# A change to a kernel

A Trainium2 kernel in raw Bass. Each change is traced through the code before it is run; then its result is given, and at the end why.

## The inputs

From the reference program:

~~~python
D_MODEL = 1024
BATCH = 1
SEQ = 256
DEPTH = 1
CHUNK = 64
Q_BLOCK = 128
EPS = 1e-6
D_ATTN = D_MODEL // 2
HEAD_DIM = 64
N_HEADS = D_ATTN // HEAD_DIM
N_IDX_HEADS = 4
IDX_DIM = 64
TOPK_MAX = 256
D_POOL = D_MODEL // 2
POOL_WINDOWS = (2, 4, 8, 16)
N_POOL_GROUPS = len(POOL_WINDOWS)
POOL_GROUP_DIM = D_POOL // N_POOL_GROUPS
N_BRANCH = 2
N_EXPERTS = 32
TOP_K_EXPERTS = 4
D_EXPERT = D_MODEL
SWIGLU_LIMIT = 7.0
SWIGLU_ALPHA = 1.702
_WIDTHS = (D_ATTN, D_ATTN, D_ATTN, N_IDX_HEADS * IDX_DIM, IDX_DIM, N_IDX_HEADS, D_POOL, N_BRANCH * D_MODEL)
D_IN_PROJ = sum(_WIDTHS)
SPLIT_OFFSETS = tuple(int(v) for v in np.cumsum(_WIDTHS)[:-1])
kernel_name = "hybrid_dsa_pool_moe_block"
_drawn_inputs = setup_inputs
def setup_inputs(seed: int = 0) -> dict:
    key = jax.random.key(seed)
    ks = jax.random.split(key, 20)
    f32 = jnp.float32
    nrm = lambda k, shape, s: jax.random.normal(k, shape, f32) * s
    return {
        "x": nrm(ks[0], (BATCH, SEQ, D_MODEL), 1.0),
        "attn_norm_g": 1.0 + nrm(ks[1], (DEPTH, D_MODEL), 0.05),
        "w_in": nrm(ks[2], (DEPTH, D_MODEL, D_IN_PROJ), D_MODEL ** -0.5),
        "q_norm_g": 1.0 + nrm(ks[3], (DEPTH, HEAD_DIM), 0.05),
        "k_norm_g": 1.0 + nrm(ks[4], (DEPTH, HEAD_DIM), 0.05),
        "pool_w": nrm(ks[5], (DEPTH, N_POOL_GROUPS, POOL_GROUP_DIM, POOL_GROUP_DIM), POOL_GROUP_DIM ** -0.5),
        "pool_b": nrm(ks[6], (DEPTH, D_POOL), 0.02),
        "pool_scale": 1.0 + nrm(ks[7], (DEPTH, D_POOL), 0.05),
        "w_branch_attn": nrm(ks[8], (DEPTH, D_ATTN, D_MODEL), D_ATTN ** -0.5),
        "w_branch_pool": nrm(ks[9], (DEPTH, D_POOL, D_MODEL), D_POOL ** -0.5),
        "w_out": nrm(ks[10], (DEPTH, D_MODEL, D_MODEL), D_MODEL ** -0.5),
        "ffn_norm_g": 1.0 + nrm(ks[11], (DEPTH, D_MODEL), 0.05),
        "router_w": nrm(ks[12], (DEPTH, D_MODEL, N_EXPERTS), D_MODEL ** -0.5),
        "router_b": nrm(ks[13], (DEPTH, N_EXPERTS), 0.01),
        "expert_w1": nrm(ks[14], (DEPTH, N_EXPERTS, D_MODEL, 2 * D_EXPERT), D_MODEL ** -0.5),
        "expert_b1": nrm(ks[15], (DEPTH, N_EXPERTS, 2 * D_EXPERT), 0.02),
        "expert_w2": nrm(ks[16], (DEPTH, N_EXPERTS, D_EXPERT, D_MODEL), D_EXPERT ** -0.5),
        "expert_b2": nrm(ks[17], (DEPTH, N_EXPERTS, D_MODEL), 0.02),
    }
def setup_inputs(seed=0):
    import zlib
    import numpy as np
    out = dict(_drawn_inputs(seed))
    spreads = {}
    factors = {'q_norm_g': 4.13, 'k_norm_g': 3.072, 'expert_b1': 5.503, 'expert_b2': 6.362}
    for name, (base, spread) in spreads.items():
        noise = np.random.default_rng([zlib.crc32(name.encode()), seed]).standard_normal(out[name].shape)
        drawn = base * np.exp(spread * noise) if base else spread * noise
        out[name] = __import__('jax').numpy.asarray(drawn.astype(out[name].dtype))
    for name, factor in factors.items():
        out[name] = (out[name] * factor).astype(out[name].dtype)
    return out
~~~

## The kernel

This version passes the check below. Parts that the changes do not touch are left out, as marked.

~~~python
from contextlib import ExitStack
import concourse.bass as bass
from concourse import mybir
F32 = mybir.dt.float32
I32 = mybir.dt.int32
ALU = mybir.AluOpType
ACT = mybir.ActivationFunctionType
AX_X = mybir.AxisListType.X
P = 128
BANK = 512
EPS = 1e-6
CHUNK = 64
# ... lines 13 to 20 left out
SLOTS = 64
FIRST_SLOTS = 64
def block_kernel(nc, x, attn_norm_g, w_in, q_norm_g, k_norm_g, pool_w, pool_b, pool_scale,
                 w_branch_attn, w_branch_pool, w_out, ffn_norm_g, router_w, router_b,
                 expert_w1, expert_b1, expert_w2, expert_b2, out):
    _, T, D = x.shape
    HD = q_norm_g.shape[1]
    DA = w_branch_attn.shape[1]
    H = DA // HD
    G = len(POOL_WINDOWS)
    E = router_w.shape[2]
    FE = expert_w2.shape[2]
    IH, ID = 4, 64
    TT = T // P
    KD = D // P
# ... lines 36 to 43 left out
    COL_U = COL_IW + IH
    COL_G = COL_U + DA
    W_IDX = COL_U - COL_IQ
    assert T == 2 * P and D == 1024 and DA == BANK and HD == 64 and FE == D and E == 32
    assert P % CHUNK == 0 and 2 * CHUNK == P and TOPK == CHUNK
    (B_IDX, B_K, B_Q, B_V, B_U, B_G0) = range(6)
    B_WA, B_WP, B_WO = B_G0 + 4, B_G0 + 5, B_G0 + 6
# ... lines 51 to 55 left out
    W1_ROWS, W2_ROWS = CHUNK_N // (2 * FE), CHUNK_N // D
    W1_CHUNKS, W2_CHUNKS = KD // W1_ROWS, KD // W2_ROWS
    CHUNKS = E * (W1_CHUNKS + W2_CHUNKS)
    SLOT_ORDER = (5, 4, 6, 7, 0, 1, 2, 3, 8, EXTRA, 9)
    BLOCK_PLACE = (9, 5, 6, 7, 0, 8)
# ... lines 61 to 67 stand in the diff
        def sem(name):
            return ctx.enter_context(nc.semaphore(name))
        ring = sb("ring", [P, RING, CHUNK_N])
        def scratch(slot, at, size):
            flat = ring[:, :, :].rearrange("p s n -> p (s n)")
            base = S0 * CHUNK_N + slot * 2048 + at
            return flat[:, base:base + size]
        hT = scratch(0, 0, KD * T).rearrange("p (k t) -> p k t", k=KD)
        kn = scratch(1, 0, TT * DA).rearrange("p (a n) -> p a n", a=TT)
        qn = scratch(1, 1024, TT * DA).rearrange("p (a n) -> p a n", a=TT)
        attnT = scratch(1, 1024, KA * T).rearrange("p (k t) -> p k t", k=KA)
        qT = scratch(2, 0, KA * T).rearrange("p (k t) -> p k t", k=KA)
        kT = scratch(2, 1024, KA * T).rearrange("p (k t) -> p k t", k=KA)
        gatesT = scratch(3, 0, 2 * KD * T).rearrange("p (k t) -> p k t", k=2 * KD)
        probs = scratch(5, 0, H * KEYS_ALL).rearrange("p (h n) -> p h n", h=H)
        probsT = scratch(6, 1024, H * KEYS_ALL)
        iqT = scratch(6, 1024, 2 * T).rearrange("p (b t) -> p b t", b=2)
        ikT = scratch(6, 1536, T)
        relu = scratch(6, 1792, IH * KEYS_ALL).rearrange("p (h n) -> p h n", h=IH)
        score = scratch(7, 1280, KEYS_ALL)
        iwT = score[0:IH, 0:T]
        xs = sb("xs", [P, TT, D])
        xn = sb("xn", [P, TT, D])
        work = sb("work", [P, 9, BANK])
        squares, diffT, pooledT, v = (work[:, 0], work[:, 1:3], work[:, 3:5], work[:, 5:7])
        diffT = diffT.rearrange("p a (b t) -> p (a b) t", b=2)
        pooledT = pooledT.rearrange("p a (b t) -> p (a b) t", b=2)
        uT = xn[:, 0, :].rearrange("p (g t) -> p g t", g=G)
        sumT = xn[:, 1, :].rearrange("p (g t) -> p g t", g=G)
        mergedT = xn[:, :, :].rearrange("p a (k t) -> p (a k) t", t=T)
        x1T = work[:, 1:5].rearrange("p a (b t) -> p a b t", b=4)
# ... lines 99 to 112 stand in the diff
        ident = sb("ident", [P, P])
        ones = sb("ones", [P, P])
        before = sb("before", [P, P])
        slot_id = sb("slot_id", [P, 2 * SLOTS])
# ... lines 117 to 119 left out
        unselected = work[:, 3, 0:KEYS_ALL]
        inv_row = put[:, :, :].rearrange("p a n -> p (a n)")
        gain_rows = pick[0:8, :, :].rearrange("p a n -> p (a n)")
        vec_rows = putT[0:10, 0:P]
        vecs = sb("vecs", [P, 34])
        V_G1, V_PB, V_PS, V_QK, V_G2, V_G2W = 0, 8, 12, 16, 18, 26
        pool_wsb = work[:, 8].rearrange("p (g d) -> p g d", g=G)
# ... lines 127 to 142 left out
        weightT = rw[:, :, :].rearrange("p k n -> p (k n)")
        place = sb("place", [P, TT, E])
        most = sb("most", [1, 8])
        most_i = sb("most_i", [1, 8], I32)
# ... lines 147 to 153 stand in the diff
        block_in = [sem(f"block_in{i}") for i in range(N_BLOCKS)]
        b2_in = sem("b2_in")
        chunk_in = [sem(f"chunk_in{i}") for i in range(RING + 1)]
        HALVES, COLUMNS = ((0, 2, 0, D), (2, 4, 0, D)), ((0, 4, 0, BANK), (0, 2, BANK, D), (2, 4, BANK, D))
        TAIL = {(E - 2, 1): HALVES, (E - 1, 0): HALVES, (E - 1, 1): COLUMNS}
        tail_parts = [(e, c, i) for (e, c), parts in TAIL.items() for i in range(len(parts))]
        part_in = [sem(f"part_in{i}") for i in range(len(tail_parts))]
        def tail_in(e, c, i):
            return part_in[tail_parts.index((e, c, i))]
        chunk_used, half_used = sem("chunk_used"), sem("half_used")
        first_gathered, first_hT = sem("first_gathered"), sem("first_hT")
        names = """gain_in idx_late consts inv_ok ident_ok vec_row_ok vec_ps vec_ok x_ss x_rms x_inv inv_diag inv_ps inv_row xT_ps hT_dve hT_act
            idx_ps ik_sb iw_ps idx_sb iw_sb k_ps q_ps kq_sq kq_ss kq_rms kq_norm dots_ps relu_ok mask_ok v_ps v_sb kT_ps kT_sb qT_ps qT_sb logit_ps masked negmax prob_ok uT_ps uT_sb
            gate_ps gate_in gate_sb prob_share probT_ps probT_sb attn_ps attnT_sb diff_ok
            pooled_ps pooled_sb branch_ps merge_ok out_ps x1_ok x1_rms
            x1T_ps x1T_act x1T_dve rw_ok groups_ps groups_sb logits2_ps rt_top rt_exp rt_ok weight_ok weightT_sb first_pick place_ps
            most_ok result_dve result_act stored bias_ok""".split()
        s = {n: sem(n) for n in names}
        dve_step, act_step, pool_step = sem("dve_step"), sem("act_step"), sem("pool_step")
        pick_ok, gathered, hTe_ok, gemm1, gate_ok, sig_ok, half_ok, glu_ok = (
            sem(n) for n in "pick_ok gathered hTe_ok gemm1 gate_ok sig_ok half_ok glu_ok".split())
        put_ok, put_ps, put_sb, actT_ps, actT_sb, gemm2, out_ok, lin_ok, rows_ok, rowsT_ps = (
            sem(n) for n in "put_ok put_ps put_sb actT_ps actT_sb gemm2 out_ok lin_ok rows_ok rowsT_ps".split())
        acc_done = sem("acc_done")
        f_w, f_pick, f_ps, f_hT, f_g1, f_gate, f_sig, f_lin, f_half, f_glu, f_actT, f_actTs, f_g2, f_out, f_ids, f_rows, f_rowsT = (
            sem("f_" + n) for n in "w pick ps hT g1 gate sig lin half glu actT actTs g2 out ids rows rowsT".split())
        block = ctx.enter_context(nc.Block())
        class Chain:
            def __init__(self, eng, step):
                self.eng, self.step, self.n = eng, step, 0
            def link(self, ins):
                self.n += 1
                ins.then_inc(self.step, 1)
                self.eng.wait_ge(self.step, self.n)
        def at_block(i):
            return ring[:, BLOCK_PLACE[i % POSITIONS], :]
        def block_w(i, width, rows=KD):
            return at_block(i)[:, 0:rows * width].rearrange("p (k n) -> p k n", k=rows)
# ... lines 192 to 209 left out
        PROB_AT = {u: BANK * j + P * i for j, job in enumerate(PROB_JOBS) for i, u in enumerate(job)}
# ... lines 211 to 213 left out
        def w2_chunk(e, c):
            at = (e + 1) * (W1_CHUNKS + W2_CHUNKS) - W2_CHUNKS
# ... lines 216 to 221 left out
        APART = [w2_chunk(e, 0) // 2 for e in range(2 * TURN - 1, E - 2, TURN)]
        SLOT, LANDED, LANDED_AT, counts = [], [], [], [0] * (RING + 1)
        for n in range(CHUNKS):
            if n in PAIRED:
                two = PAIRS[(n - PAIRED.start) // 2 % len(PAIRS)]
                at = n % 2 if n // 2 in APART else 0
# ... lines 228 to 255 left out
        def w1_dram(e, c):
            rows = W1_ROWS * P
            return expert_w1[0][bass.ds(e, 1), c * rows:(c + 1) * rows, :].rearrange("a (p k) n -> p (a k n)", p=P)
        def w2_dram(e, c):
            rows = W2_ROWS * P
            return expert_w2[0][bass.ds(e, 1), c * rows:(c + 1) * rows, :].rearrange("a (p k) n -> p (a k n)", p=P)
        def w1_wide(e, b):
            rows = 2 * W1_ROWS * P
# ... lines 264 to 266 left out
        def every(ap, step, j):
            at = j // step * step * P
# ... lines 269 to 278 left out
        def gather_first(pe, tt, half, blocks=range(4)):
# ... lines 280 to 291 left out
        def up_bias(pe, first=True):
            for q in range(4):
                dst = (ps_gate, ps_lin)[q // 2][SLOTS * (q % 2):SLOTS * (q % 2 + 1), :]
                rows = slice(E * q, E * (q + 1))
                mm = pe.matmul(dst, bias_pick[rows, :], b1_rows[rows, :], start=first, stop=not first, skip_group_check=True)
            return mm
        def up(pe, w, c, rows=range(W1_ROWS), bias_first=True):
            for a in rows:
                k = c * W1_ROWS + a
                at = (k % 4) * P + (k // 4) * SLOTS
                for q in range(4):
                    dst = (ps_gate, ps_lin)[q // 2][SLOTS * (q % 2):SLOTS * (q % 2 + 1), :]
                    col = q * BANK
# ... lines 305 to 315 left out
        def copy_act_wide(dst, src, blocks=slice(0, 4)):
            for h in range(2):
                for i in range(2):
                    last = nc.scalar.copy(dst[halves(h), :].rearrange("p (j i s) -> p i j s", i=2, s=SLOTS)[:, i, blocks, :],
                                          src[halves(i), :].rearrange("p (j h s) -> p h j s", h=2, s=SLOTS)[:, h, blocks, :])
            return last
        def down(pe, w, c, rows=range(W2_ROWS), ps=ps_out, actT=actT_e, wide=False):
            for a in rows:
                k = c * W2_ROWS + a
                at = k * SLOTS if wide else (k % 4) * P + (k // 4) * SLOTS
                for half in range(2):
                    col = a % 2 * D + half * BANK
# ... lines 328 to 338 stand in the diff
            return mm
        def inv_x1(tt):
            return stats[:, 1, 2 * tt + 1:2 * tt + 2]
        def build_pick(ids, e):
            for tt in range(TT):
                last = nc.vector.tensor_scalar(pick[:, tt, :], ids[:, 0:SLOTS], place[:, tt, bass.ds(e, 1)], inv_x1(tt),
                                               ALU.is_equal, ALU.mult)
            return last
        def build_put(ids, e):
            for tt in range(TT):
                last = nc.vector.tensor_scalar(put[:, tt, :], ids[:, :], place[:, tt, bass.ds(e, 1)],
                                               weight[:, tt, bass.ds(e, 1)], ALU.is_equal, ALU.mult)
            return last
        def build_bias_pick(e):
            return nc.vector.tensor_copy(bias_pick[:, :], mod_e[:, bass.ds(e, 1)].to_broadcast([P, SLOTS]))
        def rowsT_out(at=V_G2):
            gain = vecs[:, at:at + KD].rearrange("p (h j a) -> p j h a", h=2, a=1).to_broadcast([P, 4, 2, SLOTS])
            return nc.vector.tensor_tensor(hTe.rearrange("p (j h n) -> p j h n", j=4, h=2),
                                           ps_gather[:, :].rearrange("p (j h n) -> p j h n", j=4, h=2), gain, ALU.mult)
        def halves(parity):
            return slice(SLOTS * parity, SLOTS * (parity + 1))
        @block.sync
        def _(sp):
            for tt in range(TT):
                sp.dma_start(xs[:, tt, :], x[0, tt * P:(tt + 1) * P, :]).then_inc(x_in[tt], 16)
            def used(i):
                done, n = {B_IDX: (s["idx_ps"], 2), B_K: (s["k_ps"], TT), B_Q: (s["q_ps"], TT), B_V: (s["v_ps"], TT),
                           B_U: (s["uT_ps"], 2), B_WA: (s["branch_ps"], 2 * TT), B_WP: (s["branch_ps"], 2 * TT),
                           B_WO: (s["out_ps"], TT + 1), B_WO + 1: (s["out_ps"], 2 * TT + 1)}.get(i, (s["gate_ps"], TT * (i - B_G0 + 1)))
                sp.wait_ge(done, n)
            def load_block(i):
                if i == B_IDX:
                    dst, src = block_w(i, W_IDX), w_in[0][:, COL_IQ:COL_U]
                elif i < B_WA:
                    col = {B_K: DA, B_Q: 0, B_V: 2 * DA, B_U: COL_U}.get(i, COL_G + (i - B_G0) * BANK)
# ... lines 374 to 536 left out
        def _(act):
# ... lines 538 to 645 left out
            nc.scalar.activation(rms0, rms0, ACT.Sqrt, bias=part0, scale=1.0 / D).then_inc(s["x1_rms"], 1)
            for b in range(2):
                act.wait_ge(s["x1T_ps"], b + 1)
                nc.scalar.copy(x1T[:, b, :, :], bank[4 + b][:, :].rearrange("p (k t) -> p k t", k=4)).then_inc(s["x1T_act"], 1)
# ... lines 650 to 655 left out
            act.wait_ge(s["x1T_ps"], 3)
            nc.scalar.copy(x1T[:, 2, :, :], bank[4][:, :].rearrange("p (k t) -> p k t", k=4)).then_inc(s["x1T_act"], 1)
            act.wait_ge(s["x1_ok"], 5)
            square_sum(1, 3 * BANK // 2, BANK // 2, rms1)
            nc.scalar.activation(rms1, rms1, ACT.Sqrt, bias=more1, scale=1.0 / D).then_inc(s["x1_rms"], 1)
            for tt in range(TT):
                act.wait_ge(s["rt_top"], tt + 1)
                nc.scalar.activation(rexp[:, tt, :], logit[:, tt, :], ACT.Exp, bias=rsum[:, tt, 0:1]).then_inc(s["rt_exp"], 1)
            chain.link(nc.scalar.activation(stats[:, 0, 0:1], eps[:, 0:1], ACT.Sigmoid))
            def sigmoid_gate(e):
                act.wait_ge(gate_ok, e + 1)
                nc.scalar.activation(sig_e, gate_e, ACT.Sigmoid, scale=SWIGLU_ALPHA).then_inc(sig_ok, 1)
            def rows_out(e):
                act.wait_ge(gathered, e)
                nc.scalar.copy(rows_e, ps_gather[:, :]).then_inc(rows_ok, 1)
            def actT_out(e, wide):
# ... lines 672 to 674 left out
                else:
                    nc.scalar.copy(actT_e, ps_gate[:, :]).then_inc(actT_sb, 1)
            def putT_out(e):
                act.wait_ge(put_ps, e + 1)
                nc.scalar.copy(putT[:, :], ps_out[:, 0:T]).then_inc(put_sb, 1)
            def out_out(e):
                act.wait_ge(gemm2, e + 1)
                act.wait_ge(glu_ok, e + 2)
                nc.scalar.copy(out_e, ps_out[:, :]).then_inc(out_ok, 1)
            sigmoid_gate(0)
            act.wait_ge(put_ps, 1)
            nc.scalar.copy(weightT, ps_out[:, T:2 * T]).then_inc(s["weightT_sb"], 1)
# ... lines 687 to 689 left out
            def expert(e, wide):
                sigmoid_gate(e + 1)
                rows_out(e + 2)
                out_out(e)
# ... lines 694 to 697 left out
            with act.Fori(0, (E - 2) // TURN - 1) as i:
                for j in range(TURN):
                    expert(i * TURN + TURN + j, True)
            for h in range(2):
# ... lines 702 to 720 stand in the diff
                with act.Fori(0, PASSES * E) as n:
                    act.wait_ge(f_ps, n + 1)
                    nc.scalar.copy(putT[:, :], ps_out[:, 0:T])
                    nc.scalar.copy(rows_e, ps_gather[:, :]).then_inc(f_rows, 1)
                    act.wait_ge(f_gate, n + 1)
                    nc.scalar.activation(sig_e, gate_e, ACT.Sigmoid, scale=SWIGLU_ALPHA).then_inc(f_sig, 1)
                    act.wait_ge(f_actT, n + 1)
                    nc.scalar.copy(actT_e, ps_gate[:, :]).then_inc(f_actTs, 1)
# ... lines 729 to 737 stand in the diff
        @block.vector
        def _(dve):
            chain = Chain(dve, dve_step)
            nc.vector.memset(eps[:, :], EPS).then_inc(s["vec_ok"], 1)
            dve.wait_ge(s["vec_ps"], 1)
            nc.vector.tensor_copy(vecs[:, V_G1:V_PB], ps_out[:, V_G1:V_PB]).then_inc(s["vec_ok"], 1)
            gain = vecs[:, V_G1:V_G1 + KD].rearrange("p (k a) -> p k a", a=1).to_broadcast([P, KD, P])
            dve.wait_ge(s["vec_ok"], 2)
            def scale_xT(tt, b):
                dve.wait_ge(s["xT_ps"], 2 * tt + b + 1)
                nc.vector.tensor_tensor(hT[:, 4 * b:4 * b + 4, tt * P:(tt + 1) * P], bank[2 * tt + b][:, :].rearrange("p (k t) -> p k t", k=4),
                                        gain[:, 4 * b:4 * b + 4, :], ALU.mult).then_inc(s["hT_dve"], 1)
            def invert_rms(tt):
                dve.wait_ge(s["x_rms"], tt + 1)
                chain.link(nc.vector.reciprocal(inv_rms(tt), inv_rms(tt)))
                nc.vector.tensor_scalar(weight[:, tt, :], ident[:, :], inv_rms(tt), None, ALU.mult).then_inc(s["inv_diag"], 1)
# ... lines 754 to 759 left out
            for tt in range(TT):
                nc.vector.tensor_scalar(inv_dot(tt), inv_rms(tt), ID ** -0.5, None, ALU.mult).then_inc(s["x_inv"], 1)
                nc.vector.tensor_scalar(inv_iw(tt), inv_rms(tt), IH ** -0.5, None, ALU.mult).then_inc(s["x_inv"], 1)
                nc.vector.tensor_scalar(eps_heads(tt), stats[:, 0, tt:tt + 1], EPS / D, EPS * EPS, ALU.mult, ALU.add).then_inc(s["x_inv"], 1)
            dve.wait_ge(s["inv_ps"], 1)
            nc.vector.tensor_copy(inv_row, bank[7][:, 0:T]).then_inc(s["inv_row"], 1)
# ... lines 766 to 769 left out
            def norm_heads(n, src, dst):
                dve.wait_ge(s["kq_sq"], n + 1)
                nc.vector.tensor_reduce(head_ss[:, n, :], heads(squares), AX_X, ALU.add).then_inc(s["kq_ss"], 1)
# ... lines 773 to 775 left out
                nc.vector.tensor_tensor(heads(dst), heads(src), inv, ALU.mult).then_inc(s["kq_norm"], 1)
            dve.wait_ge(s["inv_row"], 1)
            dve.wait_ge(s["idx_ps"], 2)
            for r in range(2):
                nc.vector.tensor_tensor(ikT[ID * r:ID * (r + 1), :], bank[5][0:ID, 0:T], inv_row[0:ID, :], ALU.mult).then_inc(s["ik_sb"], 1)
# ... lines 781 to 795 left out
            nc.vector.tensor_scalar(unselected, score, (TAKEN + INADMISSIBLE) / 2, NOT_SELECTED,
                                    ALU.is_gt, ALU.mult).then_inc(s["mask_ok"], 1)
# ... lines 798 to 806 left out
            for tt in range(TT):
                dve.wait_ge(s["qT_ps"], tt + 1)
                nc.vector.tensor_scalar(qT[:, :, tt * P:(tt + 1) * P], bank[6 + tt][:, :].rearrange("p (k t) -> p k t", k=KA),
                                        qk_gain[:, 0:1], None, ALU.mult).then_inc(s["qT_sb"], 1)
# ... lines 811 to 837 left out
            nc.vector.tensor_tensor(rw[:, :, :], rw[:, :, :], gain, ALU.mult).then_inc(s["rw_ok"], 1)
# ... lines 839 to 846 left out
            for j in range(KD // 2):
# ... lines 848 to 851 left out
                nc.vector.tensor_tensor(mergedT[:, two, :], a_ps, gatesT[:, two, :], ALU.mult).then_inc(dve_step, 1)
                chain.n += 1
                chain.link(nc.vector.tensor_tensor(g_p, p_ps, g_p, ALU.mult))
                nc.vector.tensor_tensor(mergedT[:, two, :], mergedT[:, two, :], g_p, ALU.add).then_inc(s["merge_ok"], 1)
            def add_out(n, tt, cols, ps):
                dve.wait_ge(s["out_ps"], n)
                nc.vector.tensor_tensor(xs[:, tt, cols], xs[:, tt, cols], ps, ALU.add).then_inc(s["x1_ok"], 1)
            def choose(tt):
# ... lines 860 to 862 left out
                dve.wait_ge(s["logits2_ps"], tt + 1)
# ... lines 864 to 869 left out
                nc.vector.tensor_scalar(chosen[:, tt, :], chosen[:, tt, :], TAKEN / 2, None, ALU.is_lt).then_inc(s["rt_ok"], 1)
                nc.vector.tensor_scalar(rsum[:, tt, 0:1], rt8[:, tt, 0:1], -1.0, None, ALU.mult).then_inc(s["rt_top"], 1)
            def weigh(tt):
                dve.wait_ge(s["rt_exp"], tt + 1)
# ... lines 874 to 877 left out
                nc.vector.tensor_scalar(weight[:, tt, :].rearrange("p (a e) -> p a e", a=4), share, rsum[:, tt, 2:3], None,
                                        ALU.mult).then_inc(s["weight_ok"], 1)
            def locate(tt):
                dve.wait_ge(s["place_ps"], tt + 1)
                chain.link(nc.vector.scalar_tensor_tensor(out=place[:, tt, :], in0=ps_out[:, tt * E:(tt + 1) * E], scalar=1.0,
                                                          in1=chosen[:, tt, :], op0=ALU.add, op1=ALU.mult))
                nc.vector.tensor_scalar(pick[:, tt, :], slot_id[:, 0:SLOTS], place[:, tt, 0:1], inv_x1(tt),
                                        ALU.is_equal, ALU.mult).then_inc(s["first_pick"], 1)
# ... lines 886 to 889 left out
            dve.wait_ge(s["groups_ps"], 1)
            nc.vector.tensor_copy(weight[:, 0, :], bank[7][:, 0:P]).then_inc(s["groups_sb"], 1)
            choose(0)
            locate(0)
            dve.wait_ge(s["x1T_ps"], 4)
            nc.vector.tensor_copy(x1T[:, 3, 0:2, :], bank[5][:, 0:BANK // 2].rearrange("p (k t) -> p k t", k=2)).then_inc(s["x1T_dve"], 1)
            add_out(5, 1, slice(BANK + BANK // 2, D), bank[0][:, 0:BANK // 2])
            dve.wait_ge(s["x1T_ps"], 5)
            nc.vector.tensor_copy(x1T[:, 3, 2:4, :], bank[1][:, 0:BANK // 2].rearrange("p (k t) -> p k t", k=2)).then_inc(s["x1T_dve"], 1)
# ... lines 899 to 901 left out
            def rows_in(e, gain_at):
                dve.wait_ge(rowsT_ps, e + 1)
                rowsT_out(gain_at).then_inc(hTe_ok, 1)
            def by_rows(ap):
                return ap.rearrange("p (k n) -> p n k", k=KD)
            def glu(e, wide):
                dve.wait_ge(gemm1, e + 1)
                nc.vector.tensor_scalar(gate_e, ps_gate[:, :], SWIGLU_LIMIT, None, ALU.min).then_inc(gate_ok, 1)
                nc.vector.tensor_scalar(lin_e, ps_lin[:, :], SWIGLU_LIMIT, -SWIGLU_LIMIT, ALU.min, ALU.max).then_inc(lin_ok, 1)
                dve.wait_ge(gate_ok, e + 1)
                dve.wait_ge(lin_ok, e + 1)
                nc.vector.scalar_tensor_tensor(out=lin_e, in0=lin_e, scalar=1.0, in1=gate_e, op0=ALU.add,
                                               op1=ALU.mult).then_inc(half_ok, 1)
                dve.wait_ge(half_ok, e + 1)
                dve.wait_ge(sig_ok, e + 1)
                if wide:
                    lin, sig = (ap.rearrange("p (n k) -> p n k", k=KD) for ap in (lin_e, sig_e))
                    nc.vector.tensor_tensor(by_rows(act_e), lin, sig, ALU.mult).then_inc(glu_ok, 1)
                else:
                    nc.vector.tensor_tensor(act_e, lin_e, sig_e, ALU.mult).then_inc(glu_ok, 1)
            def glu_last():
                for h in range(2):
                    dve.wait_ge(gemm1, E)
                    nc.vector.tensor_scalar(pairs(gate_e, h), pairs(ps_gate, h), SWIGLU_LIMIT, None, ALU.min).then_inc(gate_ok, 1)
                    nc.vector.tensor_scalar(pairs(lin_e, h), pairs(ps_lin, h), SWIGLU_LIMIT, -SWIGLU_LIMIT,
                                            ALU.min, ALU.max).then_inc(lin_ok, 1)
                for h in range(2):
                    dve.wait_ge(gate_ok, E + h)
                    dve.wait_ge(lin_ok, E + h)
                    nc.vector.scalar_tensor_tensor(out=pairs(lin_e, h), in0=pairs(lin_e, h), scalar=1.0, in1=pairs(gate_e, h),
                                                   op0=ALU.add, op1=ALU.mult).then_inc(half_ok, 1)
                    dve.wait_ge(half_ok, E + h)
                    dve.wait_ge(sig_ok, E + h)
                    nc.vector.tensor_tensor(by_rows(act_last)[:, :, KD // 2 * h:KD // 2 * (h + 1)], pairs(lin_e, h), pairs(sig_e, h),
                                            ALU.mult).then_inc(glu_ok, 1)
            for half, (ready, done) in enumerate(((first_gathered, first_hT), (rowsT_ps, hTe_ok))):
                dve.wait_ge(ready, 1)
                gain = vecs[:, V_G2 + 4 * half:V_G2 + 4 * half + 4].rearrange("p (j a) -> p j a", a=1).to_broadcast([P, 4, SLOTS])
                nc.vector.tensor_tensor(hTe.rearrange("p (j h n) -> p j h n", j=4, h=2)[:, :, half, :],
                                        first_ps[half][:, 0:4 * SLOTS].rearrange("p (j n) -> p j n", j=4), gain, ALU.mult).then_inc(done, 1)
            build_pick(slot_id, 1).then_inc(pick_ok, 1)
            dve.wait_ge(s["place_ps"], TT + 1)
            chain.link(nc.vector.tensor_reduce(most[0:1, 0:1], ps_out[0:1, 2 * E:3 * E], AX_X, ALU.max))
            nc.vector.tensor_copy(most_i[0:1, 0:1], most[0:1, 0:1]).then_inc(s["most_ok"], 1)
            weigh(1)
            dve.wait_ge(s["weight_ok"], TT)
# ... lines 948 to 954 left out
            def expert(e, wide, gain_at):
                glu(e, wide)
                following(e, gain_at)
                build_pick(slot_id, e + 2).then_inc(pick_ok, 1)
# ... lines 959 to 969 left out
            with dve.If(most_reg > FIRST_SLOTS):
                with dve.Fori(0, PASSES) as r:
                    dve.wait_ge(acc_done, r * (2 * TT * E) + 2 * TT)
                    nc.vector.tensor_scalar(slot_id[:, :], slot_id[:, :], float(SLOTS), None, ALU.add).then_inc(f_ids, 1)
                    with dve.Fori(0, E) as e:
                        n = r * E + e
                        dve.wait_ge(f_ids, r + 1)
                        dve.wait_ge(acc_done, n * (2 * TT) + 2 * TT)
# ... lines 978 to 984 left out
                        nc.vector.tensor_scalar(lin_e, ps_lin[:, :], SWIGLU_LIMIT, -SWIGLU_LIMIT, ALU.min, ALU.max).then_inc(f_lin, 1)
                        dve.wait_ge(f_gate, n + 1)
                        dve.wait_ge(f_lin, n + 1)
                        nc.vector.scalar_tensor_tensor(out=lin_e, in0=lin_e, scalar=1.0, in1=gate_e, op0=ALU.add,
                                                       op1=ALU.mult).then_inc(f_half, 1)
                        dve.wait_ge(f_half, n + 1)
                        dve.wait_ge(f_sig, n + 1)
                        nc.vector.tensor_tensor(act_e, lin_e, sig_e, ALU.mult).then_inc(f_glu, 1)
# ... lines 993 to 999 stand in the diff
            def idle_product(n):
                for _ in range(n):
                    pe.matmul(bank[7][:, 0:P], ident[:, :], ident[:, :], start=True, stop=True)
            pe.wait_ge(s["ident_ok"], 1)
            idle_product(6)
            pe.wait_ge(s["gain_in"], 16)
            pe.transpose(ps_out[:, V_G1:V_PB], gain_rows[:, :], ident[0:8, 0:8]).then_inc(s["vec_ps"], 1)
# ... lines 1007 to 1012 left out
            def index(half):
                w = block_w(B_IDX, W_IDX)
                for b in range(2):
                    for k in range(half * KD // 2, (half + 1) * KD // 2):
                        mm = pe.matmul(bank[4][:, b * T:(b + 1) * T], w[:, k, b * P:(b + 1) * P], hT[:, k, :],
# ... lines 1018 to 1037 left out
            def project(i, tt, dst, done):
# ... lines 1039 to 1041 left out
                mm.then_inc(done, 1)
# ... lines 1043 to 1050 left out
            for tt in range(TT):
                for b in range(2):
                    for r in range(2):
                        rows = slice(ID * r, ID * (r + 1))
# ... lines 1055 to 1063 left out
            def transpose_kq(n):
                src, dst, done = (kn, bank[n], s["kT_ps"]) if n < TT else (qn, bank[4 + n], s["qT_ps"])
# ... lines 1066 to 1068 left out
                mm.then_inc(done, 1)
# ... lines 1070 to 1073 left out
            for a in range(W1_ROWS):
                at = V_G2 - V_PB + a * W1_CHUNKS
# ... lines 1076 to 1083 left out
            for tt in range(TT):
                if tt:
                    pe.wait_ge(s["v_sb"], TT)
                for h in range(H):
                    rows = slice(HD * (h % 2), HD * (h % 2 + 1))
# ... lines 1089 to 1099 left out
            def gate(c, half):
# ... lines 1101 to 1106 left out
                for b in range(2):
                    at = (2 * half + b) * P
# ... lines 1109 to 1116 left out
            def attend(tt):
                for j in range(KA):
                    for kb in range(tt + 1):
                        for h in (2 * j, 2 * j + 1):
                            at = PROB_AT[(tt, h, kb)]
# ... lines 1122 to 1158 left out
            def branches(j):
# ... lines 1160 to 1163 left out
                for n, (src, i) in enumerate(((attnT, B_WA), (pooledT, B_WP))):
                    w = block_w(i, D, KA)
                    for b in range(2):
                        at = (2 * j + b) * P
# ... lines 1168 to 1171 left out
            def project_out(tt, cols, ps, blocks=range(KD)):
                for k in blocks:
                    half, at = B_WO + cols.start // BANK, cols.start % BANK
# ... lines 1175 to 1183 left out
            def route_by_groups():
                for k in range(KD):
                    c = k % 4
                    mm = pe.matmul(bank[7][E * c:E * (c + 1), 0:P], rw[:, k, :], x1T[:, k // 4, c, :], start=(k < 4), stop=(k >= 4),
                                   skip_group_check=True, tile_position=(0, E * c))
# ... lines 1189 to 1203 left out
            def count_tokens():
                pe.matmul(ps_out[:, 2 * E:3 * E], ones[:, :], chosen[:, 1, :], start=False, stop=True,
                          skip_group_check=True).then_inc(s["place_ps"], 1)
# ... lines 1207 to 1210 left out
            def add_x1(j):
                pe.matmul(acc[j][:, :], ident[:, :], xs[:, j // 2, (j % 2) * BANK:(j % 2 + 1) * BANK], start=False, stop=True,
                          skip_group_check=True)
            def start_acc():
                pe.wait_ge(s["weightT_sb"], 1)
                pe.wait_ge(b2_in, 16 * 4)
                for j in range(2 * TT):
                    rows = slice(E * j, E * (j + 1))
# ... lines 1219 to 1259 left out
            pe.wait_ge(s["first_pick"], 1)
# ... lines 1261 to 1264 left out
            pe.wait_ge(s["first_pick"], 2)
# ... lines 1266 to 1278 left out
            def up_first():
                pe.wait_ge(first_hT, 1)
                for c in range(W1_CHUNKS):
                    w, landed = chunk_at(0, w1_chunk(0, c))
                    pe.wait_ge(*landed)
                    if c == 2:
                        pe.wait_ge(hTe_ok, 1)
# ... lines 1286 to 1288 left out
                mm.then_inc(gemm1, 1)
            def up_expert(i, j, up_chunk):
# ... lines 1291 to 1294 left out
                pe.wait_ge(hTe_ok, e + 1)
# ... lines 1296 to 1301 left out
                mm.then_inc(gemm1, 1)
            def up_last():
# ... lines 1304 to 1306 left out
                pe.wait_ge(hTe_ok, E)
# ... lines 1308 to 1311 left out
                mm.then_inc(gemm1, 1)
            def down_expert(i, j, down_chunk):
                e = i * TURN + j
                pe.wait_ge(actT_sb, e + 1)
                pe.wait_ge(put_sb, e + 1)
# ... lines 1317 to 1322 left out
                mm.then_inc(gemm2, 1)
            def down_tail(e, c, ps, actT):
                for i, (a, b, left, right) in enumerate(TAIL[e, c]):
                    pe.wait_ge(tail_in(e, c, i), 16)
                    mm = down(pe, chunk_halves(w2_chunk(e, c)), c, range(a, b), ps, actT, True)
                return mm
            def down_last(c, i):
                a, b, left, right = TAIL[E - 1, c][i]
                w = chunk_halves(w2_chunk(E - 1, c))
# ... lines 1332 to 1346 stand in the diff
                    mm = gather(pe, tt)
                mm.then_inc(gathered, 1)
            def transpose_act_expert(e, wide):
                pe.wait_ge(glu_ok, e + 1)
                (transpose_act_wide if wide else transpose_act)(pe).then_inc(actT_ps, 1)
# ... lines 1352 to 1364 left out
            def step(i, j, up_chunk, down_chunk, act_wide, rows_wide):
# ... lines 1366 to 1371 left out
                pe.wait_ge(out_ok, e + 1)
# ... lines 1373 to 1383 left out
            transpose_put(pe, ps_gather).then_inc(put_ps, 1)
            pe.wait_ge(actT_sb, E - 1)
            pe.wait_ge(put_sb, E - 1)
            pe.wait_ge(*chunk_landed(w2_chunk(E - 2, 0)))
            down(pe, chunk_halves(w2_chunk(E - 2, 0)), 0, wide=True)
            for h in range(2):
                pe.wait_ge(glu_ok, E + h)
                transpose_act_wide(pe, range(2 * h, 2 * h + 2), (ps_gate, ps_lin)[h], act_last).then_inc(actT_ps, 1)
# ... lines 1392 to 1405 stand in the diff
                with pe.Fori(0, PASSES * E) as n:
                    pe.wait_ge(f_pick, n + 1)
                    transpose_put(pe)
                    for tt in range(TT):
# ... lines 1410 to 1448 left out
~~~

## The check

Each version is built for the chip and then run in the instruction-level simulator with its race detector on. The run must end, and the outputs must be finite and agree with the reference within bounds. A version can fail by a data race, a semaphore race, a deadlock, NaN or inf, wrong values, a read of memory that it has not written, or a refusal by the build. The simulator fills memory that was never written with NaN and refuses most reads of bytes that still belong to an earlier tile. The race detector takes semaphore waits and drains, with what follows from them, as order. Queue order serves between TensorE's matmuls and transposes, except in the row-tile case below; on another engine it does not order a compute instruction's write after an earlier compute instruction's read, whatever the distance. It also counts as data races, when nothing orders them, two engines on one PSUM bank and 32-partition quadrant, reads included; two matmuls from different row tiles of one tiling mode into one bank and quadrant; and two Pool instructions in which different Q7 cores both read or both write the same 16 partitions, the cores being counted from each operand's start partition. A wait on an engine's compute instruction covers its earlier compute instructions. Most reads of SBUF or PSUM bytes last written under another tensor's name are refused, padding included.

## Change 1, to the kernel above

~~~diff
--- before.py
+++ after.py
@@ -61,7 +61,7 @@
     S0 = 1
     PAIRS = ((6, 7), (0, 1), (2, 3), (8, 9), (4, 5))
     EXTRA_LAST = 20
-    HALVED = (9, 11, 12, 13, 14, 15, 16, 17, 18, 20)
+    HALVED = (9, 11, 12, 15, 16, 20)
     with ExitStack() as ctx:
         def sb(name, shape, dt=F32):
             return ctx.enter_context(nc.sbuf_tensor(name, shape, dt))
@@ -99,14 +99,12 @@
         hTe, gate_e, sig_e, lin_e, actT_e = (work[:, i] for i in range(5))
         rows_e, out_e, act_e = hTe, lin_e, gate_e
         extra_slot = (work[:, 5:9, :].rearrange("p a n -> p (a n)"), xn[:, :, :].rearrange("p a n -> p (a n)"))
-        actT_last = work[:, 6]
-        two_out = (xn[:, 0, 0:BANK], xn[:, 0, BANK:D])
+        putT_last, actT_last, out_last = work[:, 5, 0:TT * P], work[:, 6], (work[:, 7, 0:BANK // 2], work[:, 7, BANK // 2:BANK])
         act_last = work[:, 8]
         g2_rows = work[0:KD // W1_ROWS, 7, 0:W1_ROWS * P]
         pick = sb("pick", [P, TT, SLOTS])
         put = sb("put", [P, TT, 2 * SLOTS])
         putT = sb("putT", [P, TT * P])
-        two_putT = (putT, xn[:, 1, 0:TT * P])
         bias_pick = sb("bias_pick", [P, SLOTS])
         mod_e = sb("mod_e", [P, E])
         b1_rows = sb("b1_rows", [P, BANK])
@@ -147,7 +145,7 @@
         bank = [ctx.enter_context(nc.psum_tensor(f"bank{i}", [P, BANK], F32)) for i in range(8)]
         acc = bank[0:4]
         ps_gate, ps_lin, ps_out, ps_gather = bank[4:8]
-        last_ps = (ps_gather, ps_lin)
+        last_ps = (ps_gather[:, 0:BANK // 2], ps_lin[:, 0:BANK // 2])
         first_ps = (ps_gather, bank[3])
         x_in = [sem(f"x_in{i}") for i in range(TT)]
         small_in = sem("small_in")
@@ -328,11 +326,11 @@
                     mm = pe.matmul(ps[SLOTS * half:SLOTS * (half + 1), :], actT[:, at:at + SLOTS],
                                    w[a // 2][:, col:col + BANK], start=(k == 0), stop=(k == KD - 1))
             return mm
-        def scatter(pe, done=None):
-            for tt in range(TT):
+        def scatter(pe, done=None, tiles=range(TT), at=putT, src=out_e):
+            for tt in tiles:
                 for half in range(2):
                     rows = halves(half)
-                    mm = pe.matmul(acc[2 * tt + half][:, :], putT[rows, tt * P:(tt + 1) * P], out_e[rows, :],
+                    mm = pe.matmul(acc[2 * tt + half][:, :], at[rows, tt * P:(tt + 1) * P], src[rows, :],
                                    start=False, stop=True, skip_group_check=True)
                     if done is not None:
                         mm.then_inc(done, 1)
@@ -702,19 +700,14 @@
                 act.wait_ge(gate_ok, E + h)
                 nc.scalar.activation(pairs(sig_e, h), pairs(gate_e, h), ACT.Sigmoid, scale=SWIGLU_ALPHA).then_inc(sig_ok, 1)
             act.wait_ge(put_ps, E)
-            act.wait_ge(put_sb, E - 1)
-            chain.link(nc.scalar.copy(two_putT[1][halves(1), :], putT[halves(1), :]))
-            nc.scalar.copy(two_putT[1][halves(0), :], ps_gather[halves(0), 0:T])
-            nc.scalar.copy(two_putT[0][halves(1), :], ps_gather[halves(1), 0:T]).then_inc(put_sb, 1)
+            nc.scalar.copy(putT_last, ps_gather[:, 0:T]).then_inc(put_sb, 1)
             for h in range(2):
                 act.wait_ge(actT_ps, E + h)
                 copy_act_wide(actT_last, (ps_gate, ps_lin)[h], slice(2 * h, 2 * h + 2)).then_inc(actT_sb, 1)
-            act.wait_ge(gemm2, E - 1)
-            nc.scalar.copy(two_out[0][halves(0), :], ps_out[halves(0), :])
-            nc.scalar.copy(two_out[1][halves(1), :], ps_out[halves(1), :]).then_inc(out_ok, 1)
+            out_out(E - 2)
             for h in range(2):
                 act.wait_ge(gemm2, E + h)
-                nc.scalar.copy(two_out[h][halves(1 - h), :], last_ps[h][halves(1 - h), :]).then_inc(out_ok, 1)
+                nc.scalar.copy(out_last[h], last_ps[h]).then_inc(out_ok, 1)
             act.wait_ge(s["most_ok"], 1)
             most_reg = act.value_load(most_i[0:1, 0:1], min_val=0, max_val=T)
             with act.If(most_reg > FIRST_SLOTS):
@@ -729,9 +722,9 @@
                     act.wait_ge(f_g2, n + 1)
                     nc.scalar.copy(out_e, ps_out[:, :]).then_inc(f_out, 1)
                 act.wait_ge(acc_done, 2 * TT * (PASSES * E + 1))
-            for n, tt in enumerate((1, 0)):
+            for n, (tt, done) in enumerate(((1, 1), (0, 4))):
                 cols = slice((1 - tt) * BANK, (2 - tt) * BANK)
-                act.wait_ge(acc_done, n + 2)
+                act.wait_ge(acc_done, done)
                 nc.scalar.copy(xs[:, tt, cols], acc[1 + tt][:, :]).then_inc(s["result_act"], 1)
                 act.wait_ge(s["result_act"], n + 1)
                 act.dma_start(out[0, tt * P:(tt + 1) * P, cols], xs[:, tt, cols]).then_inc(s["stored"], 16)
@@ -993,7 +986,7 @@
                 dve.wait_ge(acc_done, 2 * TT * (PASSES * E + 1))
             for tt in range(TT):
                 j, cols = 3 * tt, slice(tt * BANK, (tt + 1) * BANK)
-                dve.wait_ge(acc_done, j + 1)
+                dve.wait_ge(acc_done, 2 + tt)
                 nc.vector.tensor_tensor(xs[:, tt, cols], xs[:, tt, cols], acc[j][:, :], ALU.add).then_inc(s["result_dve"], 1)
         @block.tensor
         def _(pe):
@@ -1332,15 +1325,17 @@
                 pe.wait_ge(tail_in(E - 1, c, i), 16)
                 for r in range(a, b):
                     k = c * W2_ROWS + r
-                    for half in range(left // BANK, right // BANK):
-                        col = r % 2 * D + half * BANK
-                        mm = pe.matmul(last_ps[half][halves(1 - half), :], actT_last[:, k * SLOTS:(k + 1) * SLOTS],
-                                       w[r // 2][:, col:col + BANK], start=(k == 0), stop=(k == KD - 1))
+                    for n in range(left // (BANK // 2), right // (BANK // 2)):
+                        col = r % 2 * D + n * BANK // 2
+                        mm = pe.matmul(last_ps[n // 2][halves(n % 2), :], actT_last[:, k * SLOTS:(k + 1) * SLOTS],
+                                       w[r // 2][:, col:col + BANK // 2], start=(k == 0), stop=(k == KD - 1), skip_group_check=True)
                 return mm
-            def scatter_two(half):
-                for tt in range(TT):
-                    pe.matmul(acc[2 * tt + half][:, :], two_putT[half][:, tt * P:(tt + 1) * P], two_out[half],
-                              start=False, stop=True, skip_group_check=True).then_inc(acc_done, 1)
+            def scatter_last(half):
+                for q, tt in ((0, 0), (1, 1), (0, 1), (1, 0)):
+                    mm = pe.matmul(acc[2 * tt + half][:, q * BANK // 2:(q + 1) * BANK // 2], putT_last[halves(q), tt * P:(tt + 1) * P],
+                                   out_last[half][halves(q), :], start=False, stop=True, skip_group_check=True)
+                    if q != tt:
+                        mm.then_inc(acc_done, 1)
             def gather_expert(e):
                 pe.wait_ge(pick_ok, e)
                 for tt in range(TT):
@@ -1392,14 +1387,17 @@
             down_tail(E - 2, 1, ps_out, actT_e).then_inc(gemm2, 1)
             pe.wait_ge(put_sb, E)
             pe.wait_ge(actT_sb, E + 1)
-            for i in range(2):
-                down_last(0, i)
+            down_last(0, 0)
+            pe.wait_ge(out_ok, E - 1)
+            scatter(pe, None, range(0, 1))
+            down_last(0, 1)
+            scatter(pe, None, range(1, 2))
             down_last(1, 0).then_inc(gemm2, 1)
             down_last(1, 1)
             down_last(1, 2).then_inc(gemm2, 1)
             for half in range(2):
                 pe.wait_ge(out_ok, E + half)
-                scatter_two(half)
+                scatter_last(half)
             pe.wait_ge(s["most_ok"], 1)
             most_reg = pe.value_load(most_i[0:1, 0:1], min_val=0, max_val=T)
             with pe.If(most_reg > FIRST_SLOTS):
~~~

### Trace

1. The diff, hunk by hunk.
- `HALVED` loses 13, 14, 17 and 18.
- `two_out` (in `xn`) and `two_putT` (`putT` and a part of `xn`) go. `putT_last` is work row 5, `out_last` is the two 256-column halves of row 7, and `actT_last` stays in row 6.
- `last_ps` becomes the first 256 columns of `ps_gather` and `ps_lin`.
- `scatter` takes tiles, `at` and `src`.
- Scalar tail: one copy into `putT_last`, then `out_out(E - 2)`, then two copies into `out_last`.
- Result waits on `acc_done`: Scalar uses 1 and 4, Vector uses `2 + tt`.
- `down_last` works in 256-column pieces on partition half `n % 2`.
- `scatter_two` becomes `scatter_last`, with K=64 matmuls into column halves of `acc`.
- The PE tail scatters expert E-2 separately, around `down_last(0, 1)`.

2. `HALVED` feeds the chunks' landed counts in lines 216 to 255, which are left out. The printed lines show no effect of it that could be traced, so nothing is claimed.

3. New buffers. Could rows 5 and 7 still hold a weight chunk, since `extra_slot[0]` is `work[:, 5:9]`? The Scalar write to row 5 waits for `put_ps` at E. On PE that increment sits on the transpose printed just before the tail, while `act_last` (row 8) and `actT_last` (row 6) of the same slot are also used in this tail. Row 7 is written after `gemm2` reaches E, later still. The slot's last reader is in left-out lines. The printed lines show no conflict.

4. `putT_last`: `ps_gather[:, 0:T]` is 128 rows by 256 tokens. Rows 0-63 are expert E-2 or E-1 according to `put`'s 128 ids; `putT[rows, ...]` in `scatter` uses both row halves, 0-63 and 64-127. In normal experts `down` writes its two column halves to the two partition halves, so `put` repeats the slots in both row halves (`slot_id` is `2 * SLOTS` wide and its setup is left out). The old tail also mixed the halves of the two experts, which fits repeated ids. In the new tail both halves of `putT_last` belong to E-1, as required.

5. `down_last`, E-1. For part (0, 4, 0, 512), n is 0 and 1: `last_ps[0]`, partitions 0-63 get columns 0-255 and partitions 64-127 get columns 256-511. For part (0, 2, 512, 1024), n is 2 and 3, into `last_ps[1]` likewise. Does the `start` of n=1 clear n=0's bits? The Trainium skill's PSUM page makes the zero region one bank by the quadrants written; quadrants 0-1 and 2-3 are separate, so it does not. k runs 0 to 7 and each region is started once. M=64 and N=256 give the [64, 256] output shape.

6. Are the PSUM sources free? `ps_gather` is read by the put copy, and PE waits `put_sb` at E. `ps_lin` is read by the h=1 copy of the activations, and PE waits `actT_sb` at E+1. Both waits precede `down_last(0, 0)`.

7. `out_out(E - 2)` waits `gemm2` E-1 and `glu_ok` E, then writes `out_e`, which is `lin_e`. `glu_last` increments `glu_ok` to E and to E+1, and its second half still reads `lin_e`. Is the wait one short? The E-1st `gemm2` increment follows PE's wait for `glu_ok` at E+1 in the h loop, so Scalar inherits it. Closed.

8. Counts for a deadlock. `down_tail(E-2, 1)` raises `gemm2` to E-1; Scalar raises `out_ok` to E-1; PE waits exactly E-1 before `scatter`. `putT` still holds E-2's matrix, since the last put now goes to `putT_last`. `down_last(1, 0)` gives E and `down_last(1, 2)` gives E+1; `out_ok` follows with E and E+1. No cycle appears.

9. Row tiles in `scatter(pe, None, range(0, 1))`: half 0 uses rows 0-63 into `acc[0]`, half 1 uses rows 64-127 into `acc[1]`. Tile 1 does the same with `acc[2]` and `acc[3]`. Each bank sees one row tile. The next writes by another row tile come in `scatter_last`, after PE waits `out_ok` at E, which follows a `gemm2` increment on a later matmul. That wait covers these scatters.

10. `scatter_last(0)`, with the real numbers:
- (q=0, tt=0): rows 0-63 into `acc[0][:, 0:256]`.
- (q=1, tt=1): rows 64-127 into `acc[2][:, 256:512]`, no increment.
- (q=0, tt=1): rows 0-63 into `acc[2][:, 0:256]`, `acc_done` 1.
- (q=1, tt=0): rows 64-127 into `acc[0][:, 256:512]`, `acc_done` 2.
`putT_last[halves(q), ...]` and `out_last[half][halves(q), :]` start at partition 64q, so q chooses the row tile. The output has M=128, hence all four quadrants.

11. Are the second and third matmuls a legal pair? Both use the 64-row tiling mode, in different row tiles, and write bank `acc[2]` in the same quadrants. Disjoint columns do not separate them: the Trainium skill's PSUM page says different row tiles may not access one bank at the same time, that software must synchronise them, and that two such writes into one bank and quadrant raise a collision. The check excludes this case from queue order.

12. Is a wait placed between them? The only wait is `pe.wait_ge(out_ok, E + half)` before each call of four. Inside the loop there is none. The increment after `(0, 1)` has no PE wait behind it. The first and fourth form the same kind of pair on `acc[0]`, and two matmuls between them are no wait. The call for half 1 repeats this on `acc[3]` and `acc[1]`. Across the calls the banks differ.

13. The removed `scatter_two` used all 128 rows (K=128) in each matmul, so it had no row tiles to set against each other. Of the remaining printed small-K code, `up_bias` sends each row tile to its own bank or partition half.

14. Result reads: the increments run `acc[2]`, `acc[0]`, `acc[3]`, `acc[1]`. Scalar reads `acc[2]` at 1 and `acc[1]` at 4; Vector reads `acc[0]` at 2 and `acc[3]` at 3. These match. The total remains 4 = `2 * TT`, as the overflow path expects.

15. Weighing: arithmetic, counts and buffer lifetimes appear consistent in the printed lines. The row-tile pairs of step 11 are met on every schedule and have nothing between them. The forecast is a reported PSUM bank conflict, a data race; unseen chunk placement is a lesser risk.

Verdict before the run: it fails with a data race (chance of passing: 6 in 100).

### Result

The version failed with a data race.

~~~text
PsumBankConflict: PSUM bank conflict (core 0): PE WRITE(bank2) and the earlier PE WRITE(bank2) both use PSUM bank 2, partitions 0-31, and nothing orders them: the earlier instruction is PE instruction #2769 and engine PE is only synchronized with PE instructions through #2759. PSUM collision: two Tensor Engine matmuls from different row tiles (stationary operands at SBUF partitions 64 and 0, tiling mode 64x128) write the same PSUM bank quadrant (partitions 0-127 and 0-127) without ordering. The PE array runs different row tiles of one tiling mode concurrently; on trn2 this is NRT error 1004 (PSUM_COLLISION) at 4 or more fp32 columns per matmul and silently wrong sums at 1-2 columns.
Prior Instruction I-3291 :  PE Matmult out=[dt.float32@bank2_set+256:[[512, 128], [1, 256]]] in=[dt.float32@work_set+298496:[[4608, 64], [1, 256]], dt.float32@work_set+297600:[[4608, 64], [1, 128]]] start_tensor_calc=False stop_tensor_calc=True tile_size=(64, 128) tile_position=(64, 0) 
Current Instruction I-3292 :  PE Matmult out=[dt.float32@bank2_set:[[512, 128], [1, 256]]] in=[dt.float32@work_set+3584:[[4608, 64], [1, 256]], dt.float32@work_set+2688:[[4608, 64], [1, 128]]] start_tensor_calc=False stop_tensor_calc=True tile_size=(64, 128) tile_position=(0, 0)  update:S[acc_done]++1
~~~

## Trying a fix

Steps 11 and 12 found this fault. Bank 2 is `acc[2]`: I-3291, at SBUF partition 64, is the pair (1, 1), and I-3292, at partition 0, is (0, 1). A repair must order the first two matmuls before the last two; this covers `acc[0]` and half 1 too.

~~~diff
--- before.py
+++ after.py
@@ -1333,8 +1333,12 @@
             def scatter_last(half):
                 for q, tt in ((0, 0), (1, 1), (0, 1), (1, 0)):
+                    if (q, tt) == (0, 1):
+                        pe.wait_ge(gemm2, E + 2 + half)
                     mm = pe.matmul(acc[2 * tt + half][:, q * BANK // 2:(q + 1) * BANK // 2], putT_last[halves(q), tt * P:(tt + 1) * P],
                                    out_last[half][halves(q), :], start=False, stop=True, skip_group_check=True)
                     if q != tt:
                         mm.then_inc(acc_done, 1)
+                    elif q:
+                        mm.then_inc(gemm2, 1)
             def gather_expert(e):
                 pe.wait_ge(pick_ok, e)
~~~

`gemm2` stands at E+1 after `down_last(1, 2)`. The pair (1, 1) raises it to E+2, then E+3, and each wait also covers (0, 0), so no bank meets two unordered row tiles. No semaphore is added and `acc_done` keeps four increments. Scalar's last `gemm2` wait counts E+1, and the new increments follow that one on PE. The risks are a left-out use of `gemm2` and the part of the tail not yet run. Chance of passing: 87 in 100.

The patched version passed the check.

The run confirms that the bank conflict is gone and that reusing `gemm2` neither deadlocks nor races in the simulator; the patched version was not run on a chip. The patch cures the fault. It gives up only the overlap of the first two matmuls of each `scatter_last` call with the last two; two row tiles can still run together on different banks. The new `HALVED` was not tested alone. The try's "must" is too strong: any repair that orders the two writes of each bank from different row tiles, in either direction, would serve.

## Why change 1 failed

The deciding rule is in the check's text and in the Trainium skill's PSUM page: different row tiles may not access one bank at the same time, and software must order them. Before the change, `scatter_two` contracted over all 128 rows, so no two row tiles met. A chip would meet this fault too: the page measured error 1004 at 4 or more fp32 columns, and these matmuls have 256.

The trace in hindsight. The forecast was right, by the real cause. Steps 10 to 12 decided it, and they hold.

Step 4 is wrong where it says that rows 0-63 are expert E-2 or E-1 according to the ids: `build_put(ids, e)` fills all 128 columns of `put` from one `e`, so all rows of one transpose belong to one expert. Step 2 called lines 216 to 255 left out, but lines 222 to 227 are printed; no printed line reads `HALVED`.

Step 2 declined to judge `HALVED`, and step 3's lifetimes of `work` rows 5 and 7 and step 4's repeated ids rested on left-out lines. The patched version leaves those parts as the change made them, so its pass supports them for the simulator, as it does the waits of steps 7 and 8.

To carry over. When two TensorE matmuls of one tiling mode use different row tiles, here operands starting at partitions 0 and 64, and write one PSUM bank and quadrant, check that a completion wait or a drain, or what follows from one, orders them, even at disjoint columns.
